# A change to a kernel

A Trainium2 kernel in raw Bass. Each change is traced through the code before it is run; then its result is given, and at the end why.

## The inputs

From the reference program:

~~~python
D_MODEL = 1024
BATCH = 1
SEQ = 512
DEPTH = 1
SSD_EXPAND = 2
SSD_D_INNER = SSD_EXPAND * D_MODEL
SSD_HEAD_DIM = 64
SSD_HEADS = SSD_D_INNER // SSD_HEAD_DIM
SSD_GROUPS = 4
SSD_HEADS_PER_GROUP = SSD_HEADS // SSD_GROUPS
SSD_STATE = 128
SSD_CONV = 4
SSD_CHUNK = 128
SSD_BC = SSD_GROUPS * SSD_STATE
SSD_XBC = SSD_D_INNER + 2 * SSD_BC
SSD_IN = SSD_D_INNER + SSD_XBC + SSD_HEADS
SGU_WIDTH = D_MODEL
SGU_GROUPS = 8
SGU_GROUP_DIM = SGU_WIDTH // SGU_GROUPS
SGU_CHUNK = 128
SGU_IN = 2 * SGU_WIDTH
N_BRANCH = 2
GATE_IN = N_BRANCH * D_MODEL
IN_COLS = SSD_IN + SGU_IN + GATE_IN
MIX_WIDTH = SSD_D_INNER + SGU_WIDTH
D_FF = 2816
FFN_CONV = 3
NORM_EPS = 1e-6
LN_EPS = 1e-5
kernel_name = "hybrid_ssd_sgu_convffn_block"
~~~

The reference program's inputs, by name, type and shape:

~~~text
x: float32 [1, 512, 1024]
norm1_w: float32 [1, 1024]
w_in: float32 [1, 1024, 9248]
b_gate: float32 [1, 2048]
conv_a_w: float32 [1, 4, 3072]
conv_a_b: float32 [1, 3072]
dt_bias: float32 [1, 32]
a_log: float32 [1, 32]
d_skip: float32 [1, 32]
ssd_norm_w: float32 [1, 2048]
uv_b: float32 [1, 2048]
v_ln_w: float32 [1, 1024]
v_ln_b: float32 [1, 1024]
w_spatial: float32 [1, 8, 128, 128]
b_spatial: float32 [1, 8, 128]
w_branch: float32 [1, 3072, 1024]
w_out: float32 [1, 1024, 1024]
norm2_w: float32 [1, 1024]
w_up: float32 [1, 1024, 5632]
conv_f_w: float32 [1, 3, 5632]
conv_f_b: float32 [1, 5632]
w_down: float32 [1, 2816, 1024]
final_norm_w: float32 [1024]
~~~

## The kernel

This version passes the check below. Parts that the changes do not touch are left out, as marked.

~~~python
from contextlib import ExitStack, contextmanager
import concourse.bass as bass
from concourse import mybir
F32 = mybir.dt.float32
F32R = mybir.dt.float32r
BF16 = mybir.dt.bfloat16
ALU = mybir.AluOpType
ACT = mybir.ActivationFunctionType
P = 128
W = 512
D = 1024
S = 512
NT = S // P
KD = D // P
DI = 2048
NH = 32
HD = 64
NG = 4
HG = NH // NG
SG = 8
FF = 2816
KF = FF // P
FC = KF // 2
NORM_EPS, LN_EPS = 1e-6, 1e-5
# ... lines 25 to 27 left out
Q_B, Q_C, Q_X0, Q_Z, Q_V, Q_U, Q_GB, Q_PB, Q_GA, Q_PA, Q_WO, Q_UP = 0, 1, 2, 3, 10, 12, 14, 16, 18, 20, 24, 26
Q_DOWN = Q_UP + FC
UNITS = 4 * Q_DOWN + KF
J_PAR, J_N1, J_DT, J_CUM, J_TOT, J_PART = 0, 1, 9, 10, 11, 12
J_SSD, SSD_JOBS = 16, 24
# ... lines 33 to 40 left out
A_HEAD = (2, 3, 4, 5, 6, 7, 8, 9)
A_XS = (10, 11, 12, 13)
A_YD, A_OFF, A_ST = (14, 16, 19, 22), (None, 17, 20, 23), (15, 18, 21, None)
C_CAW, C_CAB, C_N1, C_N2, C_SN, C_BS, C_CFB, C_CF2, C_CF0 = 0, 96, 120, 128, 136, 152, 160, 204, 256
class Steps:
    def __init__(self, eng, sem):
        self.eng, self.sem, self.base, self.k = eng, sem, 0, 0
    def mark(self, ins):
        ins.then_inc(self.sem, 1)
        self.k += 1
        return self.base + self.k
    def wait(self, value):
        self.eng.wait_ge(self.sem, value)
    def link(self, ins):
        self.wait(self.mark(ins))
    @contextmanager
    def loop(self, n, per):
        base = self.base + self.k
        with self.eng.Fori(0, n) as i:
            self.base, self.k = base + i * per, 0
            yield i
            assert self.k == per, f"steps of the body: {self.k}, not {per}"
        self.base, self.k = base + n * per, 0
def hybrid_block(nc, x, norm1_w, w_in, b_gate, conv_a_w, conv_a_b, dt_bias, a_log, d_skip,
                 ssd_norm_w, uv_b, v_ln_w, v_ln_b, w_spatial, b_spatial, w_branch, w_out,
                 norm2_w, w_up, conv_f_w, conv_f_b, w_down, final_norm_w, out):
    ds = bass.ds
# ... lines 68 to 74 left out
    with ExitStack() as ctx:
        def sb(name, shape, dt=F32, where=ctx):
            return where.enter_context(nc.sbuf_tensor(name, shape, dt))
        def sem(name):
            return ctx.enter_context(nc.semaphore(name))
        raw = sb("raw", [P, 2, 2, W])
        whi = sb("whi", [P, 4, 2, W], F32R)
        wlo = sb("wlo", [P, 4, 2, W], F32R)
        t1h = sb("t1h", [P, KD, S], F32R)
        t1l = sb("t1l", [P, KD, S], F32R)
        ident = sb("ident", [P, P])
        tri = sb("tri", [P, P])
        par = sb("par", [P, 344])
        convx = sb("convx", [P, 2, W + 4])
        rst = sb("rst", [P, 4 * NT])
# ... lines 90 to 99 stand in the diff
        prow = sb("prow", [P, 3, P], where=s0)
        s0.close()
        s1 = ExitStack()
        yy = sb("yy", [P, NT, DI], where=s1)
        s2 = ExitStack()
        bf = sb("bf", [P, NG, S], where=s2)
        cf = sb("cf", [P, NG, S], where=s2)
# ... lines 107 to 111 left out
        dif = sb("dif", [P, 2, NT, P], where=s2)
# ... lines 113 to 119 left out
        conv1 = sb("conv1", [P, 2, W], where=s2)
# ... lines 121 to 123 left out
        acum = sb("acum", [P, NT, NH], where=s2)
# ... lines 125 to 152 left out
        mg = sb("mg", [P, NT, D], where=s3)
# ... lines 154 to 168 left out
        conv2 = sb("conv2", [P, 4, W])
# ... lines 170 to 175 left out
        acc = ctx.enter_context(nc.psum_tensor("acc", [P, NT, W], F32))
        aux = ctx.enter_context(nc.psum_tensor("aux", [P, 4, W], F32))
# ... lines 178 to 182 left out
        acc_free = sem("acc_free")
        aux_ready = sem("aux_ready")
        aux_free = sem("aux_free")
# ... lines 186 to 188 left out
        prow_in = sem("prow_in")
# ... lines 190 to 196 left out
        squares = sem("squares")
        msq_ready = sem("msq_ready")
        rst_ready = sem("rst_ready")
        normed = sem("normed")
# ... lines 201 to 212 left out
        silu_ready = sem("silu_ready")
        cur_ready = sem("cur_ready")
        exp_ready = sem("exp_ready")
# ... lines 216 to 221 left out
        y_ready = sem("y_ready")
# ... lines 223 to 229 left out
        flo = sem("flo")
        fsilu = sem("fsilu")
        fconv = sem("fconv")
        fprod = sem("fprod")
# ... lines 234 to 239 left out
        T_X, T_UP = 8, 8 + 4 * NG
        block = ctx.enter_context(nc.Block())
        @block.sync
        def _(sp):
            def unit(q, p, halves):
                if not (isinstance(q, int) and 4 * q + p < 2):
                    sp.wait_ge(lo_ready, 4 * q + p - 1)
                for dst, src in halves:
                    sp.dma_start(dst, src).then_inc(loaded[p % 2], 16)
            def chunk(q, view, k0, col):
                for p in range(4):
# ... lines 251 to 256 stand in the diff
            with sp.Fori(0, NG - 1) as j:
                chunk(Q_Z + 2 * j, win_v, 0, Z0 + j * W)
                chunk(Q_Z + 1 + 2 * j, win_v, 0, X0 + W + j * W)
            chunk(Q_Z + 2 * (NG - 1), win_v, 0, Z0 + (NG - 1) * W)
            row = lambda a: a.rearrange("l n -> (l n)").partition_broadcast(P)
            sp.wait_ge(cur_ready, 2 * NG)
            sp.dma_start(uvb[:, :], row(uv_b)).then_inc(rows_in, 16)
            sp.dma_start(lnw[:, :], row(v_ln_w)).then_inc(rows_in, 16)
            sp.dma_start(lnb[:, :], row(v_ln_b)).then_inc(rows_in, 16)
# ... lines 266 to 293 left out
        def _(pool):
            st = Steps(pool, pool_steps)
            def lo(q, p):
                n = 4 * q + p
                pool.wait_ge(hi_ready, n + 1)
                nc.gpsimd.tensor_tensor(wlo[:, p, :, :], raw[:, p % 2, :, :], whi[:, p, :, :].bitcast(F32),
                                        ALU.subtract).then_inc(lo_ready, 1)
            n_root = [0]
            def root(i, lo=0, hi=NT):
                n_root[0] += 1
                pool.wait_ge(msq_ready, n_root[0])
                cut = slice(i * NT + lo, i * NT + hi)
                nc.gpsimd.tensor_tensor(rst[:, cut], msq[:, cut], minus_half[:, lo:hi], ALU.pow).then_inc(rst_ready, 1)
            for t, v in ((ident, 0.0), (tri, 1.0), (ones, 1.0), (convx, 0.0)):
                nc.gpsimd.memset(t[:], v).then_inc(consts, 1)
            nc.gpsimd.memset(minus_half[:, :], -0.5).then_inc(y_ready, 1)
            pool.wait_ge(y_ready, 1)
            pool.wait_ge(consts, 4)
            nc.gpsimd.affine_select(out=ident[:, :], in_=ident[:, :], compare_op=ALU.not_equal, fill=1.0,
# ... lines 313 to 319 stand in the diff
            for i in range(3):
                nc.gpsimd.affine_select(out=sel[:, :, :], in_=sel[:, :, :], compare_op=ALU.not_equal,
# ... lines 322 to 328 stand in the diff
                qz = Q_Z + 2 * j
                lo(qz + 1, 0)
                lo(qz + 1, 1)
                lo(qz + 1, 2)
                lo(qz + 1, 3)
                for c in range(NT):
                    g8 = ds(j * HG, HG)
                    if c < 3:
                        pool.wait_ge(xdt_ready, 4 * j + c + 1)
                        pool.wait_ge(aux_ready, J_SSD + SSD_JOBS * j + (A_ST[c - 1] + 1 if c else 0))
# ... lines 339 to 342 left out
                    if c in (1, 2):
# ... lines 344 to 346 left out
                        nc.gpsimd.tensor_tensor(sv, sv, etot[:, c, g8].unsqueeze(2).to_broadcast([P, HG, HD]),
                                                ALU.mult).then_inc(state_dec, 1)
                    if c:
                        pool.wait_ge(yt_ready, 3 * j + c)
                    else:
                        pool.wait_ge(aux_free, J_SSD + SSD_JOBS * j + A_YD[0] + 1)
                    pool.wait_ge(acc_free, 4 * qz + c + 1)
                    nc.gpsimd.tensor_tensor(yy[:, c, ds(j * W, W)], yt[:, :], zs[:, c, :],
                                            ALU.mult).then_inc(y_ready, 1)
                    lo(qz + 2, c)
            with pool.Fori(0, NG - 1) as j:
                group(j)
# ... lines 359 to 365 stand in the diff
                if t == 0:
                    pool.wait_ge(rows_in, 48)
# ... lines 368 to 373 stand in the diff
            root(3)
            with pool.Fori(0, FC - 1) as i:
                for p in range(4):
                    lo(Q_UP + 1 + i, p)
            for n in range(KF):
                lo(Q_DOWN + n // 4, n % 4)
            for t in range(NT):
                root(0, t, t + 1)
        @block.scalar
        def _(act):
            st = Steps(act, act_steps)
# ... lines 385 to 401 left out
            def conv_in(a, f, tile):
                act.wait_ge(acc_ready, 4 * a + f + 1)
                if not (isinstance(tile, int) and tile < 2):
                    act.wait_ge(conv_ready, tile - 1)
                nc.scalar.activation(convx[:, f % 2, 3:3 + W], acc[:, f, :], ACT.Copy).then_inc(acc_free, 1)
            def conv_silu(f, tile, dst):
                act.wait_ge(conv_ready, tile + 1)
                nc.scalar.activation(dst, conv1[:, f % 2, :], ACT.Silu).then_inc(silu_ready, 1)
            def conv_chunk(a, tile, dst, between):
                hi(a + 1, 0)
                hi(a + 1, 1)
                hi(a + 1, 2)
# ... lines 414 to 438 stand in the diff
                nc.scalar.activation(xn[:, t, :], xr[:, t, :], ACT.Square,
                                     accum_out=ssq[:, t:t + 1]).then_inc(squares, 1)
            act.dma_start(wdt[:, :, :], win_v[:, :, DT0:DT0 + NH]).then_inc(wdt_in, 16)
            act.dma_start(small[:, 0, :], dt_bias.rearrange("l n -> (l n)").partition_broadcast(P)).then_inc(small_in, 16)
# ... lines 443 to 450 stand in the diff
                if k in (3, 5, 7):
                    hi(Q_B, (k - 1) // 2)
            act.wait_ge(wdt_in, 16)
            nc.scalar.activation(wdth[:, :, :], wdt[:, :, :], ACT.Copy).then_inc(wdt_hi, 1)
            nothing = lambda where: None
            def decay_tables(where):
                if where == 0:
                    act.wait_ge(consts, 11)
                    act.wait_ge(aux_free, J_CUM + 1)
                    nc.scalar.activation(eac[:, :, :], acum[:, :, :], ACT.Exp).then_inc(cum_exp, 1)
                    act.wait_ge(cum_ready, 1)
                    nc.scalar.activation(etot[:, :, :], etot[:, :, :], ACT.Exp).then_inc(cum_exp, 1)
                    nc.scalar.activation(dsd[:, :, :], dsd[:, :, :], ACT.Exp).then_inc(cum_exp, 1)
# ... lines 464 to 469 stand in the diff
            conv_chunk(Q_B, 0, lambda f: bf[:, f, :], nothing)
            act.wait_ge(dt_pre, 1)
            nc.scalar.activation(dex[:, :, :], du[:, :, :], ACT.Exp).then_inc(dt_exp, 1)
            act.wait_ge(small_in, 48)
            st.link(nc.scalar.activation(small[:, 1, :], small[:, 1, :], ACT.Exp))
            act.wait_ge(dt_one, 1)
# ... lines 476 to 501 stand in the diff
                    if t == 0:
# ... lines 503 to 514 stand in the diff
                        current(j + 1, 0)
# ... lines 516 to 529 stand in the diff
                nc.scalar.activation(cut, cut, func).then_inc(done, 1)
            def activated(q, i, dst, func, done):
                for p in range(3):
                    hi(q + 1, p)
                for t in range(NT):
                    activate(q, t, i, dst, func, done)
                    if t == 2:
                        hi(q + 1, 3)
            GELU = ACT.Gelu_apprx_tanh
# ... lines 539 to 544 stand in the diff
            split_yb = lambda *ks: [aux_split(J_YB + k, t2h[:, k, :]) for k in ks]
            hi(Q_GB + 2, 0)
            hi(Q_GB + 2, 1)
            split_yb(0, 1)
# ... lines 549 to 595 left out
            for t in range(NT):
                act.wait_ge(acc_free, 4 * (Q_WO + 1) + t + 1)
                nc.scalar.activation(hn[:, t, :], hh[:, t, :], ACT.Square,
                                     accum_out=ssq[:, NT + t:NT + t + 1]).then_inc(squares, 1)
            def ffn(i, first=False):
# ... lines 601 to 612 left out
                for f in range(2):
                    act.wait_ge(fprod, 2 * i + f + 1)
                    nc.scalar.activation(fth[:, ds(2 * i + f, 1), :], conv2[:, 2 + f, :].unsqueeze(1),
                                         ACT.Copy).then_inc(fhi, 1)
            ffn(0, first=True)
            act.preload_act_table(ACT.Silu)
            with act.Fori(0, FC - 1) as i:
                ffn(i + 1)
            for n in range(4, KF):
# ... lines 622 to 628 stand in the diff
        def _(dve):
            st = Steps(dve, dve_steps)
            V = nc.vector
            tok = lambda ap: ap.unsqueeze(1).to_broadcast([P, NT, NH])
            v4 = lambda ap: ap.rearrange("p (t n) -> p t n", t=4)
            vh = lambda ap: ap.rearrange("p (h d) -> p h d", h=HG)
            heads = lambda ap: ap.unsqueeze(2).to_broadcast([P, HG, HD])
            flat = lambda ap: ap.rearrange("p t n -> p (t n)")
            causal = tri[:, :].unsqueeze(1).to_broadcast([P, 4, P])
            n_root = [0]
            def rsqrt(i, src, n, eps, wait=True):
                V.tensor_scalar(msq[:, i * NT:(i + 1) * NT], src, 1.0 / n, eps, ALU.mult,
                                ALU.add).then_inc(msq_ready, 1)
# ... lines 642 to 683 stand in the diff
            V.tensor_tensor(dpre[:, :, :], bank3(J_DT), tok(small[:, 0, :]), ALU.add).then_inc(aux_free, 1)
            dve.wait_ge(aux_free, J_DT + 1)
            V.scalar_tensor_tensor(du[:, :, :], dpre[:, :, :], -1.0, dpre[:, :, :], ALU.mult,
                                   ALU.min).then_inc(dt_pre, 1)
            dve.wait_ge(dt_exp, 1)
            V.tensor_scalar(du[:, :, :], dex[:, :, :], 1.0, None, ALU.add).then_inc(dt_one, 1)
            dve.wait_ge(dt_one, 1)
            st.link(V.scalar_tensor_tensor(dex[:, :, :], du[:, :, :], 1.0, dex[:, :, :], ALU.subtract, ALU.subtract))
            st.link(V.reciprocal(adt[:, :, :], du[:, :, :]))
# ... lines 693 to 702 left out
            src = acum[:, :, :].rearrange("p t (g h) -> p (t g) h", g=NG)
            for i in range(2):
                st.link(V.tensor_copy(parb[:, :, :], src))
                st.link(V.tensor_copy(part[:, :, i, :], parb[:, :, :]))
                ins = V.tensor_tensor(part[:, :, 2, :], src, part[:, :, i, :], ALU.subtract)
                if i == 0:
                    st.link(ins)
                    src = part[:, :, 2, :]
            ins.then_inc(part_ready, 1)
            dve.wait_ge(aux_ready, J_TOT + 1)
# ... lines 713 to 722 stand in the diff
                bank = lambda k: aux[:, (J_SSD + k) % 4, :]
                g8 = ds(HG * j, HG)
                def exponent(h):
# ... lines 726 to 734 stand in the diff
                def tokens(c):
                    dve.wait_ge(aux_ready, base + A_XS[c] + 1)
                    V.tensor_tensor(vh(xdt[:, c, :]), vh(bank(A_XS[c])), heads(dt[:, c, g8]),
                                    ALU.mult).then_inc(xdt_ready, 1)
                    V.tensor_tensor(vh(dx[:, c, :]), vh(bank(A_XS[c])), heads(small[:, 2, g8]),
                                    ALU.mult).then_inc(aux_free, 1)
                dve.wait_ge(aux_ready, base + A_BT + 1)
                V.tensor_copy(bt[:, :, :], v4(bank(A_BT))).then_inc(aux_free, 1)
                dve.wait_ge(aux_ready, base + A_CB + 1)
                V.tensor_tensor(cbm[:, :, :], v4(bank(A_CB)), causal, ALU.mult).then_inc(aux_free, 1)
# ... lines 745 to 754 left out
            def ssd_chunk(j, c):
                base = J_SSD + SSD_JOBS * j
                bank = lambda k: aux[:, (J_SSD + k) % 4, :]
# ... lines 758 to 761 left out
                if c:
# ... lines 763 to 766 left out
                    dve.wait_ge(aux_free, base + A_OFF[c] + 1)
                    V.tensor_tensor(yt[:, :], yt[:, :], dx[:, c, :], ALU.add).then_inc(yt_ready, 1)
                if c < NT - 1:
                    dve.wait_ge(aux_ready, base + A_ST[c] + 1)
                    if c:
                        dve.wait_ge(state_dec, 2 * j + c)
                        V.tensor_tensor(state[:, :], bank(A_ST[c]), state[:, :], ALU.add).then_inc(aux_free, 1)
                    else:
                        V.tensor_copy(state[:, :], bank(A_ST[c])).then_inc(aux_free, 1)
            with st.loop(NG - 1, 12) as j:
# ... lines 777 to 785 stand in the diff
            def biased(a, i, dst, bias, col):
                for t in range(NT):
                    dve.wait_ge(acc_ready, 4 * a + t + 1)
                    V.tensor_tensor(dst[:, t, ds(i * W, W)], acc[:, t, :], bias[:, ds(col + i * W, W)],
                                    ALU.add).then_inc(acc_free, 1)
            dve.wait_ge(rows_in, 48)
# ... lines 792 to 800 stand in the diff
                                ALU.mult).then_inc(aux_free, 1)
            for t in range(NT):
                dve.wait_ge(uv_act, NT + t + 1)
                for i in range(2):
                    last = st.mark(V.bn_stats(bns[:, t, i, :], vv[:, t, i * W:(i + 1) * W]))
                st.wait(last)
                st.link(V.bn_aggr(bna[:, t, :], bns[:, t, :, :].rearrange("p a b -> p (a b)")))
            rsqrt(2, bna[:, :, 1], 1, LN_EPS)
            for t in range(NT):
# ... lines 810 to 815 stand in the diff
            for g in range(SG):
                dve.wait_ge(aux_ready, J_MIX + g + 1)
                ug = uu[:, :, g * P:(g + 1) * P]
                V.scalar_tensor_tensor(ug, v4(aux[:, (J_MIX + g) % 4, :]), par[:, C_BS + g:C_BS + g + 1], ug,
                                       ALU.add, ALU.mult).then_inc(aux_free, 1)
            dve.wait_ge(gate_rows_in, 16)
            biased(Q_GB, 0, mg, bgt, D)
# ... lines 823 to 869 left out
            def residual(a, c, *tiles):
                for t in tiles or range(NT):
                    dve.wait_ge(acc_ready, 4 * a + t + 1)
                    cut = slice(c * W, (c + 1) * W)
                    V.tensor_tensor(hh[:, t, cut], acc[:, t, :], hh[:, t, cut], ALU.add).then_inc(acc_free, 1)
            dve.wait_ge(xr_again, 16)
            residual(Q_WO, 0)
            on_channels = lambda k: transposed(J_N2 + k, t1l[:, k, :], t1h[:, k, :], par[:, C_N2 + k:C_N2 + k + 1])
            for k in range(4):
                on_channels(k)
# ... lines 880 to 886 stand in the diff
                ins = V.tensor_scalar(diag[:, t * P:(t + 1) * P], ident[:, :], rst[:, 3 * NT + t:3 * NT + t + 1], None,
                                      ALU.mult)
            ins.then_inc(diag_ready, 1)
            dve.wait_ge(aux_ready, J_RB + 1)
            V.tensor_copy(rbc[:, :], aux[:, J_RB % 4, :]).then_inc(aux_free, 1)
            dve.wait_ge(aux_free, J_RB + 1)
            def ffn(i):
                a, tile = Q_UP + i, T_UP + 4 * i
                def scaled(f):
                    if f >= 2:
                        dve.wait_ge(conv_ready, tile + f - 1)
                    dve.wait_ge(acc_ready, 4 * a + f + 1)
# ... lines 899 to 923 stand in the diff
                    V.tensor_tensor(ftl[:, ds(2 * i + f, 1), :], conv2[:, 2 + f, :].unsqueeze(1),
                                    fth[:, ds(2 * i + f, 1), :].bitcast(F32), ALU.subtract).then_inc(flo, 1)
            ffn(0)
            with st.loop(FC - 1, 8) as i:
                ffn(i + 1)
            residual(Q_DOWN, 0)
            dve.wait_ge(fnw_in, 16)
# ... lines 931 to 940 stand in the diff
            MM = nc.tensor.matmul
            def unit(n, slot, first, last, a, acts, ks, kind, at=None):
                pe.wait_ge(lo_ready, n + 1)
                ah, al = acts
                for t in range(4):
                    if first and not (isinstance(a, int) and a == 0):
                        pe.wait_ge(acc_free, 4 * a + t - 3)
                    for r, k in enumerate(ks):
                        for i, (w, x) in enumerate(((whi, ah), (whi, al), (wlo, ah))):
                            flags = dict(start=first and r == 0 and i == 0, stop=last and r == 1 and i == 2)
                            if kind == "tokens":
                                ins = MM(acc[:, t, :], x[:, k, t * P:(t + 1) * P], w[:, slot, r, :], **flags)
                            elif kind == "channels":
                                ins = MM(acc[:, t, :], w[:, slot, r, t * P:(t + 1) * P], x[:, k, :], **flags)
                            else:
                                ins = MM(acc[:, t, :], w[:, slot, t // 2, r * 256 + t % 2 * P:r * 256 + t % 2 * P + P],
# ... lines 957 to 967 left out
            def job(n, k=None):
                if not (isinstance(n, int) and n < 4):
                    pe.wait_ge(aux_free, n - 3)
                return aux[:, (n if k is None else k) % 4, :]
            def turn(n, src, last_inc=aux_ready):
                bank = job(n)
                for t in range(NT):
                    ins = nc.tensor.transpose(bank[:, t * P:(t + 1) * P], src(t), ident[:, :])
                ins.then_inc(aux_ready, 1)
            t1, t2 = (t1h, t1l), (t2h, t2l)
            pe.wait_ge(consts, 6)
            pe.wait_ge(prow_in, 9 * 16)
# ... lines 980 to 987 stand in the diff
                    pe.wait_ge(wdt_lo, 1)
                    bank = job(J_DT)
                    for t in range(NT):
                        for k in range(KD):
                            for i, (x, w) in enumerate(((t1h, wdth), (t1l, wdth), (t1h, wdtl))):
                                ins = MM(bank[:, t * NH:(t + 1) * NH], x[:, k, t * P:(t + 1) * P], w[:, k, :],
                                         start=k == 0 and i == 0, stop=k == KD - 1 and i == 2)
                    ins.then_inc(aux_ready, 1)
            gemm(Q_B, Q_B, t1, "channels", raw_dt, parts=J_N1)
# ... lines 997 to 1002 left out
            def parts_over(p):
                if p == 0:
                    pe.wait_ge(part_ready, 1)
                    for g in range(NG):
                        bank = job(J_PART + g)
                        for t in range(NT):
                            ins = nc.tensor.transpose(bank[0:3 * HG, t * P:(t + 1) * P],
# ... lines 1010 to 1015 left out
            def decays(j):
                base = J_SSD + SSD_JOBS * j
                bank = lambda k: job(base + k, J_SSD + k)
# ... lines 1019 to 1021 left out
                def tokens(c):
                    b = bank(A_XS[c])
                    for f in range(4):
                        ins = nc.tensor.transpose(b[:, f * P:(f + 1) * P], xf[:, f, c * P:(c + 1) * P], ident[:, :])
                    ins.then_inc(aux_ready, 1)
                def between(p):
                    if p == 0:
                        pe.wait_ge(cur_ready, 2 * j + 2)
                        b = bank(A_BT)
                        for c in range(NT):
                            ins = nc.tensor.transpose(b[:, c * P:(c + 1) * P], bcur[:, c * P:(c + 1) * P], ident[:, :])
                        ins.then_inc(aux_ready, 1)
                        b = bank(A_CB)
                        for c in range(NT):
                            cc = slice(c * P, (c + 1) * P)
                            ins = MM(b[:, cc], bcur[:, cc], ccur[:, cc], start=True, stop=True)
                        ins.then_inc(aux_ready, 1)
                        head(0)
                        head(1)
                    elif p == 1:
                        for h in (2, 3, 4, 5):
                            head(h)
# ... lines 1044 to 1055 stand in the diff
                bank = lambda k: job(base + k, J_SSD + k)
                def between(c):
                    if c == 0:
                        pe.wait_ge(m_ready, HG * j + HG)
                        pe.wait_ge(xdt_ready, NT * j + NT)
                    b = bank(A_YD[c])
                    for h in range(HG):
                        cut = slice(h * HD, (h + 1) * HD)
                        ins = MM(b[:, cut], mm[:, h, c, :], xdt[:, c, cut], start=True, stop=True)
                    ins.then_inc(aux_ready, 1)
# ... lines 1066 to 1077 left out
            last = chunks(NG - 1)
# ... lines 1079 to 1145 left out
            for t in range(4):
                for n in range(KF - 4, KF):
                    if t == 0:
                        pe.wait_ge(lo_ready, 4 * Q_DOWN + n + 1)
                    for r in range(2):
                        k = 2 * (n - half) + r
                        for i, (w, x) in enumerate(((whi, fth), (whi, ftl), (wlo, fth))):
                            ins = MM(acc[:, t, :], x[:, k, t * P:(t + 1) * P], w[:, n % 4, r, :], start=False,
# ... lines 1154 to 1172 left out
~~~

## The check

Each version is built for the chip and then run in the instruction-level simulator with its race detector on. The run must end, and the outputs must be finite and agree with the reference within bounds. A version can fail by a data race, a semaphore race, a deadlock, NaN or inf, wrong values, a read of memory that it has not written, or a refusal by the build. The simulator fills memory that was never written with NaN and refuses most reads of bytes that still belong to an earlier tile.

## Change 1, to the kernel above

~~~diff
--- before.py
+++ after.py
@@ -90,10 +90,8 @@
         msq = sb("msq", [P, 4 * NT])
         minus_half = sb("minus_half", [P, NT])
         ssq = sb("ssq", [P, 3 * NT])
-        ssy = sb("ssy", [P, NT, NG])
         bns = sb("bns", [P, NT, 2, 6])
         bna = sb("bna", [P, NT, 2])
-        junk = sb("junk", [P, W], BF16)
         s0 = ExitStack()
         xr = sb("xr", [P, NT, D], where=s0)
         xn = sb("xn", [P, NT, D], where=s0)
@@ -251,6 +249,16 @@
                     unit(q, p, [(raw[:, p % 2, r, :], view[:, k0 + 2 * p + r, ds(col, W)]) for r in range(2)])
             for t in range(NT):
                 sp.dma_start(xr[:, t, :], x_v[:, t, :]).then_inc(x_in[t], 16)
+            sp.dma_start(prow[0:96, 0, :], conv_a_w.rearrange("l k (t p) -> (l k t) p", p=P)).then_inc(prow_in, 16)
+            sp.dma_start(prow[96:120, 0, :], conv_a_b.rearrange("l (t p) -> (l t) p", p=P)).then_inc(prow_in, 16)
+            sp.dma_start(prow[120:128, 0, :], norm1_w.rearrange("l (t p) -> (l t) p", p=P)).then_inc(prow_in, 16)
+            sp.dma_start(prow[0:8, 1, :], norm2_w.rearrange("l (t p) -> (l t) p", p=P)).then_inc(prow_in, 16)
+            sp.dma_start(prow[8:24, 1, :], ssd_norm_w.rearrange("l (t p) -> (l t) p", p=P)).then_inc(prow_in, 16)
+            sp.dma_start(prow[24:32, 1, :], b_spatial.rearrange("l g p -> (l g) p")).then_inc(prow_in, 16)
+            sp.dma_start(prow[32:76, 1, :], conv_f_b.rearrange("l (t p) -> (l t) p", p=P)).then_inc(prow_in, 16)
+            cfw = conv_f_w.rearrange("l k (t p) -> (l k t) p", p=P)
+            sp.dma_start(prow[76:120, 1, :], cfw[88:132, :]).then_inc(prow_in, 16)
+            sp.dma_start(prow[0:88, 2, :], cfw[0:88, :]).then_inc(prow_in, 16)
             chunk(Q_B, win_v, 0, B0)
             chunk(Q_C, win_v, 0, C0)
             chunk(Q_X0, win_v, 0, X0)
@@ -313,7 +321,10 @@
                                     base=0, pattern=[[-1, P]], channel_multiplier=1).then_inc(consts, 1)
             nc.gpsimd.affine_select(out=tri[:, :], in_=tri[:, :], compare_op=ALU.is_ge, fill=0.0,
                                     base=0, pattern=[[1, P]], channel_multiplier=-1).then_inc(consts, 1)
-            root(0)
+            for t in range(NT):
+                root(0, t, t + 1)
+            for p in range(4):
+                lo(Q_B, p)
             for t in (sel, acb):
                 nc.gpsimd.memset(t[:], 0.0).then_inc(consts, 1)
             pool.wait_ge(consts, 8)
@@ -322,7 +333,7 @@
                                         fill=1.0, base=-HG * i, pattern=[[-1, HG], [0, P]],
                                         channel_multiplier=1).then_inc(consts, 1)
                 pool.wait_ge(consts, 9 + i)
-            for q in range(Q_Z + 1):
+            for q in range(Q_C, Q_Z + 1):
                 for p in range(4):
                     lo(q, p)
             def group(j):
@@ -359,7 +370,6 @@
             group(NG - 1)
             for p in range(4):
                 lo(Q_U, p)
-            root(1)
             root(2)
             for t in range(NT):
                 pool.wait_ge(ln_ready, t + 1)
@@ -368,6 +378,7 @@
                 st.link(nc.gpsimd.tensor_tensor(vv[:, t, :], vv[:, t, :], lnw[:, :], ALU.mult))
                 nc.gpsimd.tensor_tensor(vv[:, t, :], vv[:, t, :], lnb[:, :], ALU.add).then_inc(v_ready, 1)
                 lo(Q_U + 1, t)
+            root(1)
             with pool.Fori(0, Q_UP + 1 - Q_GB) as i:
                 for p in range(4):
                     lo(Q_GB + i, p)
@@ -414,25 +425,15 @@
                 between(0)
                 conv_in(a, 0, tile)
                 conv_in(a, 1, tile + 1)
-                conv_silu(0, tile, dst(0))
                 between(1)
                 conv_in(a, 2, tile + 2)
+                conv_silu(0, tile, dst(0))
+                conv_in(a, 3, tile + 3)
                 conv_silu(1, tile + 1, dst(1))
-                conv_in(a, 3, tile + 3)
                 hi(a + 1, 3)
                 between(2)
                 conv_silu(2, tile + 2, dst(2))
                 conv_silu(3, tile + 3, dst(3))
-            act.dma_start(prow[0:96, 0, :], conv_a_w.rearrange("l k (t p) -> (l k t) p", p=P)).then_inc(prow_in, 16)
-            act.dma_start(prow[96:120, 0, :], conv_a_b.rearrange("l (t p) -> (l t) p", p=P)).then_inc(prow_in, 16)
-            act.dma_start(prow[120:128, 0, :], norm1_w.rearrange("l (t p) -> (l t) p", p=P)).then_inc(prow_in, 16)
-            act.dma_start(prow[0:8, 1, :], norm2_w.rearrange("l (t p) -> (l t) p", p=P)).then_inc(prow_in, 16)
-            act.dma_start(prow[8:24, 1, :], ssd_norm_w.rearrange("l (t p) -> (l t) p", p=P)).then_inc(prow_in, 16)
-            act.dma_start(prow[24:32, 1, :], b_spatial.rearrange("l g p -> (l g) p")).then_inc(prow_in, 16)
-            act.dma_start(prow[32:76, 1, :], conv_f_b.rearrange("l (t p) -> (l t) p", p=P)).then_inc(prow_in, 16)
-            cfw = conv_f_w.rearrange("l k (t p) -> (l k t) p", p=P)
-            act.dma_start(prow[76:120, 1, :], cfw[88:132, :]).then_inc(prow_in, 16)
-            act.dma_start(prow[0:88, 2, :], cfw[0:88, :]).then_inc(prow_in, 16)
             act.preload_act_table(ACT.Copy)
             for t in range(NT):
                 act.wait_ge(x_in[t], 16)
@@ -443,8 +444,6 @@
             act.dma_start(small[:, 1, :], a_log.rearrange("l n -> (l n)").partition_broadcast(P)).then_inc(small_in, 16)
             act.dma_start(small[:, 2, :], d_skip.rearrange("l n -> (l n)").partition_broadcast(P)).then_inc(small_in, 16)
             hi(Q_B, 0)
-            act.wait_ge(rst_ready, 1)
-            nc.scalar.activation(xn[:, NT - 1, :], xr[:, NT - 1, :], ACT.Copy, scale=rst[:, NT - 1:NT]).then_inc(normed, 1)
             act.wait_ge(aux_free, J_PAR + 1)
             for k in range(KD):
                 aux_split(J_N1 + k, t1h[:, k, :], par[:, C_N1 + k:C_N1 + k + 1])
@@ -464,6 +463,10 @@
                     for g in range(NG):
                         act.wait_ge(aux_ready, J_PART + g + 1)
                         nc.scalar.activation(acb[0:3 * HG, g, :], aux[0:3 * HG, (J_PART + g) % 4, :], ACT.Copy).then_inc(aux_free, 1)
+                elif where == 1:
+                    act.wait_ge(silu_ready, 8)
+                    current(0, 0)
+                    current(0, 1)
             def current(g, which):
                 src, dst = ((bf, bcur), (cf, ccur))[which]
                 nc.scalar.activation(dst[:, :].unsqueeze(1), src[:, ds(g, 1), :], ACT.Copy).then_inc(cur_ready, 1)
@@ -476,26 +479,19 @@
             nc.scalar.activation(dln[:, :, :], du[:, :, :], ACT.Ln).then_inc(dt_ln, 1)
             conv_chunk(Q_C, 4, lambda f: cf[:, f, :], nothing)
             conv_chunk(Q_X0, T_X, lambda f: xf[:, f, :], decay_tables)
-            act.wait_ge(silu_ready, 8)
-            current(0, 0)
-            current(0, 1)
             def decay(j, *hs):
                 for h in hs:
                     act.wait_ge(aux_free, J_SSD + SSD_JOBS * j + A_HEAD[h] + 1)
-                    last = st.mark(nc.scalar.activation(dif[:, h % 2, :, :], dif[:, h % 2, :, :], ACT.Relu, scale=-1.0))
-                st.wait(last)
-                for h in hs:
-                    nc.scalar.activation(dif[:, h % 2, :, :], dif[:, h % 2, :, :], ACT.Exp,
-                                         scale=-1.0).then_inc(exp_ready, 1)
+                    nc.scalar.activation(dif[:, h % 2, :, :], dif[:, h % 2, :, :], ACT.Exp).then_inc(exp_ready, 1)
             def beside_z(j):
                 a = Q_Z + 2 * j
                 hi(a + 1, 0)
+                act.preload_act_table(ACT.Exp)
                 decay(j, 0, 1)
                 hi(a + 1, 1)
                 decay(j, 2, 3)
-                decay(j, 4, 5)
                 hi(a + 1, 2)
-                decay(j, 6, 7)
+                decay(j, 4, 5, 6, 7)
                 act.preload_act_table(ACT.Silu)
                 for t in range(NT):
                     act.wait_ge(acc_ready, 4 * a + t + 1)
@@ -503,12 +499,7 @@
                         act.wait_ge(y_ready, 4 * j + 1)
                     nc.scalar.activation(zs[:, t, :], acc[:, t, :], ACT.Silu).then_inc(acc_free, 1)
                 hi(a + 1, 3)
-            def y_square(j, c):
-                act.wait_ge(y_ready, NT * j + c + 2)
-                act.wait_ge(squares, NT + NT * j + c)
-                nc.scalar.activation(junk[:, :], yy[:, c, ds(j * W, W)], ACT.Square,
-                                     accum_out=ssy[:, c, ds(j, 1)]).then_inc(squares, 1)
-            with st.loop(NG - 1, HG) as j:
+            with act.Fori(0, NG - 1) as j:
                 beside_z(j)
                 def between(where):
                     if where == 1:
@@ -516,14 +507,10 @@
                     elif where == 2:
                         act.wait_ge(aux_ready, J_SSD + SSD_JOBS * j + SSD_JOBS)
                         current(j + 1, 1)
-                    y_square(j, where)
                 conv_chunk(Q_Z + 1 + 2 * j, T_X + 4 + 4 * j, lambda f: xf[:, f, :], between)
-                y_square(j, 3)
             beside_z(NG - 1)
             for p in range(4):
                 hi(Q_V + 1, p)
-            for c in range(NT):
-                y_square(NG - 1, c)
             def activate(a, t, i, dst, func, done):
                 act.wait_ge(acc_free, 4 * a + t + 1)
                 cut = dst[:, t, ds(i * W, W)]
@@ -539,6 +526,12 @@
             for t in range(NT):
                 activate(Q_V, t, 0, vv, GELU, uv_act)
             activated(Q_V + 1, 1, vv, GELU, uv_act)
+            for t in range(NT):
+                act.wait_ge(y_ready, NT * NG + 1)
+                nc.scalar.activation(mg[:, 2 * (t % 2):2 * (t % 2) + 2, :].rearrange("p a n -> p (a n)"), yy[:, t, :],
+                                     ACT.Square, accum_out=ssq[:, NT + t:NT + t + 1]).then_inc(squares, 1)
+                if t == 1:
+                    act.wait_ge(squares, 2 * NT)
             with act.Fori(0, 2) as i:
                 activated(Q_U + i, i, uu, GELU, uv_act)
             activated(Q_GB, 0, mg, ACT.Sigmoid, g_act)
@@ -622,7 +615,7 @@
                 hi(Q_DOWN + n // 4, n % 4)
             for t in range(NT):
                 act.wait_ge(acc_free, 4 * (Q_DOWN + 1) + t + 1)
-                act.wait_ge(squares, 2 * NT + NT * NG + t)
+                act.wait_ge(squares, 3 * NT + t)
                 nc.scalar.activation(conv2[:, 0:2, :].rearrange("p a n -> p (a n)"), hh[:, t, :], ACT.Square,
                                      accum_out=ssq[:, 2 * NT + t:2 * NT + t + 1]).then_inc(squares, 1)
         @block.vector
@@ -642,42 +635,62 @@
                 n_root[0] += 1
                 if wait:
                     dve.wait_ge(rst_ready, n_root[0])
+            def rsqrt_tile(t, i):
+                V.tensor_scalar(msq[:, t:t + 1], ssq[:, i:i + 1], 1.0 / D, NORM_EPS, ALU.mult,
+                                ALU.add).then_inc(msq_ready, 1)
+                n_root[0] += 1
             n_hi = [0]
             def transposed(job, dst_l, dst_h, scale=1.0):
                 n_hi[0] += 1
                 dve.wait_ge(aux_hi, n_hi[0])
                 V.scalar_tensor_tensor(dst_l, aux[:, job % 4, :], scale, dst_h.bitcast(F32), ALU.mult,
                                        ALU.subtract).then_inc(aux_free, 1)
-            dve.wait_ge(squares, NT)
-            rsqrt(0, ssq[:, 0:NT], D, NORM_EPS)
-            for t in range(NT - 1):
+            for t in range(NT):
+                dve.wait_ge(squares, t + 1)
+                rsqrt_tile(t, t)
+                if t == NT - 1:
+                    dve.wait_ge(aux_ready, J_PAR + 1)
+                    last = st.mark(V.tensor_copy(par[:, 0:248], aux[:, 0, 0:248]))
+                    V.tensor_copy(par[:, 256:344], aux[:, 0, 256:344]).then_inc(aux_free, 1)
+                dve.wait_ge(rst_ready, t + 1)
                 V.tensor_scalar(xn[:, t, :], xr[:, t, :], rst[:, t:t + 1], None, ALU.mult).then_inc(normed, 1)
-            dve.wait_ge(aux_ready, J_PAR + 1)
-            st.link(V.tensor_copy(par[:, 0:248], aux[:, 0, 0:248]))
-            V.tensor_copy(par[:, 256:344], aux[:, 0, 256:344]).then_inc(aux_free, 1)
+            st.wait(last)
             dve.wait_ge(aux_free, J_PAR + 1)
             for k in range(KD):
                 transposed(J_N1 + k, t1l[:, k, :], t1h[:, k, :], par[:, C_N1 + k:C_N1 + k + 1])
             dve.wait_ge(wdt_hi, 1)
             V.tensor_tensor(wdtl[:, :, :], wdt[:, :, :], wdth[:, :, :].bitcast(F32), ALU.subtract).then_inc(wdt_lo, 1)
-            def conv(f, taps, wcols, bcol, dst):
-                off = 4 - taps
-                src = convx[:, f % 2, :]
-                st.link(V.tensor_scalar(dst, src[:, off:off + W], par[:, wcols[0]], par[:, bcol], ALU.mult, ALU.add))
-                for i in range(1, taps):
-                    ins = V.scalar_tensor_tensor(dst, src[:, off + i:off + i + W], par[:, wcols[i]], dst,
-                                                 ALU.mult, ALU.add)
-                    if i < taps - 1:
-                        st.link(ins)
+            class Conv:
+                def __init__(self, f, taps, wcols, bcol, dst, ready):
+                    self.f, self.taps, self.wcols, self.bcol, self.dst, self.ready = f, taps, wcols, bcol, dst, ready
+                    self.i = 0
+                def step(self):
+                    i, off = self.i, 4 - self.taps + self.i
+                    src = convx[:, self.f % 2, off:off + W]
+                    if i == 0:
+                        self.ready()
+                        ins = V.tensor_scalar(self.dst, src, par[:, self.wcols[0]], par[:, self.bcol], ALU.mult, ALU.add)
                     else:
+                        st.wait(self.last)
+                        ins = V.scalar_tensor_tensor(self.dst, src, par[:, self.wcols[i]], self.dst, ALU.mult, ALU.add)
+                    if i == self.taps - 1:
                         ins.then_inc(conv_ready, 1)
+                    else:
+                        self.last = st.mark(ins)
+                    self.i += 1
             def conv_a(a, f, tile, col):
-                dve.wait_ge(acc_free, 4 * a + f + 1)
-                if not (isinstance(tile, int) and tile < 2):
-                    dve.wait_ge(silu_ready, tile - 1)
-                conv(f, 4, [ds(C_CAW + 24 * i + col, 1) for i in range(4)], ds(C_CAB + col, 1), conv1[:, f % 2, :])
-            for f in range(4):
-                conv_a(Q_B, f, f, 16 + f)
+                def ready():
+                    dve.wait_ge(acc_free, 4 * a + f + 1)
+                    if not (isinstance(tile, int) and tile < 2):
+                        dve.wait_ge(silu_ready, tile - 1)
+                return Conv(f, 4, [ds(C_CAW + 24 * i + col, 1) for i in range(4)], ds(C_CAB + col, 1),
+                            conv1[:, f % 2, :], ready)
+            def conv_pair(a, f, tile, col):
+                two = [conv_a(a, f + i, tile + i, col + i) for i in range(2)]
+                for i in (0, 0, 1, 0, 1, 0, 1, 1):
+                    two[i].step()
+            conv_pair(Q_B, 0, 0, 16)
+            conv_pair(Q_B, 2, 2, 18)
             bank3 = lambda job: aux[:, job % 4, 0:P].rearrange("p (t h) -> p t h", t=NT)
             dve.wait_ge(aux_ready, J_DT + 1)
             dve.wait_ge(small_in, 48)
@@ -713,10 +726,10 @@
             V.tensor_copy(etot[:, :, :], bank3(J_TOT)).then_inc(aux_free, 1)
             dve.wait_ge(aux_free, J_TOT + 1)
             V.tensor_tensor(dsd[:, :, :], etot[:, :, :], acum[:, :, :], ALU.subtract).then_inc(cum_ready, 1)
-            for f in range(4):
-                conv_a(Q_C, f, 4 + f, 20 + f)
-            for f in range(4):
-                conv_a(Q_X0, f, T_X + f, f)
+            for f in (0, 2):
+                conv_pair(Q_C, f, 4 + f, 20 + f)
+            for f in (0, 2):
+                conv_pair(Q_X0, f, T_X + f, f)
             dve.wait_ge(cum_exp, 3)
             def beside_z(j):
                 base = J_SSD + SSD_JOBS * j
@@ -726,9 +739,10 @@
                     dve.wait_ge(aux_ready, base + A_HEAD[h] + 1)
                     if h >= 2:
                         dve.wait_ge(m_ready, HG * j + h - 1)
-                    V.tensor_tensor(dif[:, h % 2, :, :], v4(bank(A_HEAD[h])),
-                                    acum[:, :, ds(HG * j + h, 1)].to_broadcast([P, NT, P]),
-                                    ALU.subtract).then_inc(aux_free, 1)
+                    for c in range(NT):
+                        ins = V.tensor_scalar(dif[:, h % 2, c, :], bank(A_HEAD[h])[:, c * P:(c + 1) * P],
+                                              acum[:, c, ds(HG * j + h, 1)], 0.0, ALU.subtract, ALU.min)
+                    ins.then_inc(aux_free, 1)
                 def masked(h):
                     dve.wait_ge(exp_ready, HG * j + h + 1)
                     V.tensor_tensor(mm[:, h, :, :], dif[:, h % 2, :, :], cbm[:, :, :], ALU.mult).then_inc(m_ready, 1)
@@ -777,9 +791,9 @@
                 beside_z(j)
                 for c in range(3):
                     ssd_chunk(j, c)
-                for f in range(4):
-                    conv_a(Q_Z + 1 + 2 * j, f, T_X + 4 + 4 * j + f, 4 * j + 4 + f)
+                conv_pair(Q_Z + 1 + 2 * j, 0, T_X + 4 + 4 * j, 4 * j + 4)
                 ssd_chunk(j, 3)
+                conv_pair(Q_Z + 1 + 2 * j, 2, T_X + 4 + 4 * j + 2, 4 * j + 6)
             beside_z(NG - 1)
             for c in range(NT):
                 ssd_chunk(NG - 1, c)
@@ -792,9 +806,6 @@
             dve.wait_ge(y_ready, NT * NG + 1)
             with dve.Fori(0, 2) as i:
                 biased(Q_V + i, i, vv, uvb, D)
-            dve.wait_ge(squares, NT + NT * NG)
-            st.link(V.reduce_sum(ssq[:, NT:2 * NT], ssy[:, :, :], mybir.AxisListType.X))
-            rsqrt(1, ssq[:, NT:2 * NT], DI, NORM_EPS, wait=False)
             for i in range(2):
                 dve.wait_ge(aux_ready, J_WT + i + 1)
                 V.tensor_tensor(wst[:, 4 * i:4 * i + 4, :], v4(aux[:, (J_WT + i) % 4, :]), causal,
@@ -810,6 +821,8 @@
                 r = rst[:, 2 * NT + t:2 * NT + t + 1]
                 V.tensor_scalar(vv[:, t, :], vv[:, t, :], bna[:, t, 0:1], r, ALU.subtract,
                                 ALU.mult).then_inc(ln_ready, 1)
+            dve.wait_ge(squares, 2 * NT)
+            rsqrt(1, ssq[:, NT:2 * NT], DI, NORM_EPS, wait=False)
             with dve.Fori(0, 2) as i:
                 biased(Q_U + i, i, uu, uvb, 0)
             dve.wait_ge(uv_act, 4 * NT)
@@ -880,7 +893,7 @@
             residual(Q_WO + 1, 1)
             for k in range(4, KD):
                 on_channels(k)
-            dve.wait_ge(squares, 2 * NT + NT * NG)
+            dve.wait_ge(squares, 3 * NT)
             st.link(V.memset(ones2[:, :], 1.0))
             rsqrt(3, ssq[:, NT:2 * NT], D, NORM_EPS)
             for t in range(NT):
@@ -899,25 +912,35 @@
                     V.tensor_tensor(convx[:, f % 2, 3:3 + W], acc[:, f, :], rbc[:, :], ALU.mult).then_inc(acc_free, 1)
                 def conv_f(f):
                     col = 2 * i + f if f < 2 else KF + 2 * i + f - 2
-                    dve.wait_ge(acc_free, 4 * a + f + 1)
-                    if not isinstance(i, int):
-                        dve.wait_ge(flo if f >= 2 else fprod, 2 * i)
-                    conv(f, 3, [ds(C_CF0 + col, 1), ds(C_CF0 + 2 * KF + col, 1), ds(C_CF2 + col, 1)],
-                         ds(C_CFB + col, 1), conv2[:, f, :])
+                    def ready():
+                        dve.wait_ge(acc_free, 4 * a + f + 1)
+                        if not isinstance(i, int):
+                            dve.wait_ge(flo if f >= 2 else fprod, 2 * i)
+                    return Conv(f, 3, [ds(C_CF0 + col, 1), ds(C_CF0 + 2 * KF + col, 1), ds(C_CF2 + col, 1)],
+                                ds(C_CFB + col, 1), conv2[:, f, :], ready)
                 def product(f):
                     dve.wait_ge(conv_ready, tile + 2 + f + 1)
                     dve.wait_ge(fsilu, 2 * i + f + 1)
                     V.tensor_tensor(conv2[:, 2 + f, :], conv2[:, f, :], conv2[:, 2 + f, :],
                                     ALU.mult).then_inc(fprod, 1)
+                g0, g1, v0, v1 = (conv_f(f) for f in range(4))
                 scaled(0)
+                g0.step()
                 scaled(1)
-                conv_f(0)
+                g0.step()
+                g1.step()
+                g0.step()
+                g1.step()
                 scaled(2)
-                conv_f(1)
+                g1.step()
+                v0.step()
                 scaled(3)
-                conv_f(2)
+                v0.step()
+                v1.step()
+                v0.step()
+                v1.step()
                 product(0)
-                conv_f(3)
+                v1.step()
                 product(1)
                 for f in range(2):
                     dve.wait_ge(fhi, 2 * i + f + 1)
@@ -931,10 +954,9 @@
             for t in range(NT):
                 residual(Q_DOWN + 1, 1, t)
                 r = rst[:, t:t + 1]
-                dve.wait_ge(squares, 2 * NT + NT * NG + t + 1)
-                V.tensor_scalar(msq[:, t:t + 1], ssq[:, 2 * NT + t:2 * NT + t + 1], 1.0 / D, NORM_EPS, ALU.mult,
-                                ALU.add).then_inc(msq_ready, 1)
-                dve.wait_ge(rst_ready, n_root[0] + t + 1)
+                dve.wait_ge(squares, 3 * NT + t + 1)
+                rsqrt_tile(t, 2 * NT + t)
+                dve.wait_ge(rst_ready, n_root[0])
                 V.scalar_tensor_tensor(hh[:, t, :], hh[:, t, :], r, fnw[:, :], ALU.mult, ALU.mult).then_inc(final, 1)
         @block.tensor
         def _(pe):
@@ -980,8 +1002,14 @@
             for i, n in enumerate((P, 120, 88)):
                 ins = nc.tensor.transpose(aux[:, 0, i * P:i * P + n], prow[0:n, i, :], ident[0:n, 0:n])
             ins.then_inc(aux_ready, 1)
-            pe.wait_ge(normed, NT)
-            for k in range(KD):
+            banks = [job(J_N1 + k) for k in range(3)]
+            for t in range(NT):
+                pe.wait_ge(normed, t + 1)
+                for k, bank in enumerate(banks):
+                    ins = nc.tensor.transpose(bank[:, t * P:(t + 1) * P], xn[:, t, k * P:(k + 1) * P], ident[:, :])
+                    if t == NT - 1:
+                        ins.then_inc(aux_ready, 1)
+            for k in range(3, KD):
                 turn(J_N1 + k, lambda t: xn[:, t, k * P:(k + 1) * P])
             def raw_dt(p):
                 if p == 3:
@@ -1044,12 +1072,10 @@
                     elif p == 2:
                         head(6)
                         head(7)
+                    else:
                         pe.wait_ge(silu_ready, T_X + 4 * j + 4)
-                        tokens(0)
-                        tokens(1)
-                    else:
-                        tokens(2)
-                        tokens(3)
+                        for c in range(NT):
+                            tokens(c)
                 return between
             def chunks(j):
                 base = J_SSD + SSD_JOBS * j
~~~

### Trace

1. Hunks in order.
- `ssy` and `junk` are removed; the later SBUF tensors shift down by about 1 KiB.
- The nine `prow` DMAs move from ACT to SP.
- Pool: four per-tile `root(0, t, t + 1)`; `lo(Q_B, p)` goes ahead of the `sel`/`acb` memsets; `root(1)` moves after `root(2)`.
- ACT: `conv_chunk` is reordered; the `xn` tile 3 scale is removed; `current(0, *)` moves into `decay_tables` at `where == 1`; `decay` becomes one Exp; `y_square` is replaced by four Squares of `yy` into `mg`, counted on `squares`.
- DVE: `rsqrt_tile`; the `par` copies move inside the norm loop; convs become interleaved `Conv` steps; `exponent` becomes four `tensor_scalar`; `rsqrt(1)` moves; the thresholds on `squares` change.
- PE: the first three norm transposes go by token tile; `tokens` goes to `p == 3`.

2. First norm. ACT squares four tiles, so `squares` reaches 1 to 4. DVE at t waits `t + 1`, writes `msq[:, t:t+1]`, and Pool's root t+1 waits `msq_ready` t+1. DVE then waits `rst_ready` t+1 before overwriting `xn[:, t, :]`. ACT's Square wrote that tile as scratch, and the chain squares, msq, rst orders the two writes. Tile 3 now comes from DVE, so `normed` still reaches 4.

3. Does t = 3 block? DVE waits `aux_ready` J_PAR + 1 = 1. PE needs `consts` 6 and `prow_in` 144. The first comes before Pool's roots; the nine DMAs, now on SP, give 9 × 16 = 144. SP issues them after the `xr` loads and before any unit that waits on `lo_ready`, so nothing there holds them back.

4. The first `par` copy is marked but no longer waited for at once, and the second carries `aux_free`. ACT reads `par[:, C_N1 + k]` (columns 120 to 127, first copy) after `aux_free` 1. The Trainium skill calls the VectorE queue strict FIFO in its tensor engine page, which supports order of execution; the skill's DRAIN warning concerns a same-engine read, and for that DVE executes `st.wait(last)` before its own use of `par`. ACT's reading rests on in-order completion of two DVE writes. This is a small residual doubt.

5. PE banks: `job(1)`, `job(2)`, `job(3)` have n < 4 and no wait; they are banks 1, 2, 3, while `par` sits in bank 0. The t = 3 transposes give three increments of `aux_ready`, in job order. `turn(4)` then waits `aux_free` 1. No bank is shared.

6. Does Pool's `lo(Q_B, 3)` hold `sel` too long? It needs ACT's hi at k = 7, which needs PE transposes and DVE's `transposed` for the earlier jobs. None needs `sel` or `acb`; their first printed ACT wait, `consts` 11, is in the Q_X0 chunk. No cycle arises.

7. Root order. DVE issues tiles 1 to 4, then `rsqrt(2)` as 5, `rsqrt(1)` as 6, `rsqrt(3)` as 7, and final tiles 8 to 11. Pool does root(0) four times, root(2), root(1), root(3), then four: the same numbering. The index passed to each matches.

8. Convs. `conv_pair` steps 0,0,1,0,1,0,1,1 give four steps each; three marks per conv, twelve per chunk, matching `st.loop(NG - 1, 12)`. For tiles 0 and 1 the ACT order is `conv_in` 0, `conv_in` 1, both before `conv_in` 2 waits `conv_ready` 1. Pair 2 waits `silu_ready` 1 and 2; ACT issues `conv_silu(0)` before `conv_in(3)`, which waits `conv_ready` 2, met by the first pair. Then `conv_silu(1)` follows and frees buffer 1. A middle tile, 8: `conv_in` waits 7, from the previous chunk. The FFN has two marks for each of four convs, 8 as the loop states. Same-tensor steps wait on `self.last`.

9. `decay(4, 5, 6, 7)`: Exp of 4 increments `exp_ready`, DVE masks 4 and gives `m_ready`, `exponent(6)` waits for it at `HG * j + 5`, and ACT then meets `aux_free` for head 6. Each increment is on its own instruction, so progress continues. The clamp `min(x, 0)` equals the former negated Relu and Exp. `acum[:, c, ds(...)]` is a [P, 1] scalar, legal on DVE; one tensor input is in PSUM.

10. `decay_tables(1)` waits `silu_ready` 8: Q_B and Q_C gave 4 + 4, all earlier on ACT. PE's `tokens` at `p == 3` keeps jobs 10 to 13 after heads 2 to 9.

11. `mg` as scratch: ACT waits `y_ready` 17 (one from `minus_half` and 16 products), the same guard DVE uses before writing `vv`. The slice is 2 × 1024 = 2048, equal to `yy[:, t, :]`. DVE's later `biased(Q_GB, 0, mg, ...)` comes after its wait on `squares` 8, so the overwrite is ordered. The full overlay is in left-out lines.

12. The wait inside that loop: t = 2 rewrites `mg[:, 0:2]`, and the code has `if t == 1: act.wait_ge(squares, 2 * NT)`. What is the count there? The first norm gave 4. t = 0 makes it 5, t = 1 makes it 6. The wait asks for 8. The increments for 7 and 8 are the Squares at t = 2 and t = 3, which stand behind this wait on the same ACT queue.

13. Could another increment supply them? The removed `y_square` waited `NT + NT * j + c`, starting at 4 with nothing else counted, and the new thresholds agree: DVE waits 8 after these four, 12 after the `hn` Squares, and 12 + t + 1 for the last. The `hn` Squares come later on ACT too. No printed increment lies elsewhere, and a hidden one would make those thresholds meaningless.

14. Consequence: ACT stops with `squares` at 6. DVE reaches `dve.wait_ge(squares, 2 * NT)` and stops, at the latest, so `msq_ready` 6 never comes and Pool's `root(1)` stops. The run cannot end.

15. Ranking: the wait for 8 at count 6 is certain on every schedule. The `par` copy order and the unseen overlay under `mg` are only possibilities, and the former is covered by FIFO order. The expected result is a deadlock in ACT's Square loop over `yy`.

Verdict before the run: it deadlocks (chance of passing: 2 in 100).

### Result

The version deadlocked.

~~~text
DeadlockException: Deadlock detected!
simulate(): machine quiescent with 17 timeline(s) still parked — deadlock:
  core 0 I-1127: parked on SemWait { wait: SyncWait { sync_type: semaphore, id: 102, ant_name: Some("hi_ready"), wait_mode: sem_ge_imm, wait_value: Some(53), wait_reg: None }, receive_overhead_ns: 35 }
  core 0 I-1693: parked on SemWait { wait: SyncWait { sync_type: semaphore, id: 123, ant_name: Some("squares"), wait_mode: sem_ge_imm, wait_value: Some(8), wait_reg: None }, receive_overhead_ns: 4 }
  core 0 I-3213: parked on SemWait { wait: SyncWait { sync_type: semaphore, id: 123, ant_name: Some("squares"), wait_mode: sem_ge_imm, wait_value: Some(8), wait_reg: None }, receive_overhead_ns: 7 }
[cut]
~~~

## Trying a fix

Steps 12 to 14 found this fault. Two cut-message lines show `squares` awaited at 8, matching the ACT and DVE waits; `hi_ready` 53 is Pool's `lo(Q_U + 1, 0)`. The repair must count only the two Squares already issued: 4 + 2 = 6, or `NT + 2`.

~~~diff
--- before.py
+++ after.py
@@ -532,5 +532,5 @@
                                      ACT.Square, accum_out=ssq[:, NT + t:NT + t + 1]).then_inc(squares, 1)
                 if t == 1:
-                    act.wait_ge(squares, 2 * NT)
+                    act.wait_ge(squares, NT + 2)
             with act.Fori(0, 2) as i:
                 activated(Q_U + i, i, uu, GELU, uv_act)
~~~

At t = 1 the count is 6, so ACT goes on, and both halves of `mg` are finished before t = 2 and 3 rewrite them. DVE's 8, 12 and 13 to 16 then follow. The risk is in what the stall hid: `rsqrt(1)` with `wait=False` no longer has a later wait on `rst_ready` behind it, though Pool's units from `Q_GB` likely order its readers, and the interleaved FFN convolutions are now reached. Chance of passing: 80 in 100.

The patched version passed the check.

The pass confirms that waiting for 6 ends the stall and that no later fault shows in the simulator; it was not run on a chip. The patch cures the fault. The wait asks for one Square more than t = 2 needs, since t = 2 reuses only what t = 0 wrote; t = 3 needs both. The forecast's "no longer has a later wait on `rst_ready` behind it" is false: `rsqrt(3, ...)` waits for 7. That Pool's units order the readers was a guess at left-out lines.

## Why change 1 failed

The rule is from the code: an in-order engine must not wait for a count that only its own later instructions supply. Before the change, `y_square` waited for `NT + NT * j + c`, which is just the total of the Squares that ACT had already issued. A chip would be harmed too: the Trainium skill's page on hangs lists unsatisfiable semaphore waits as a cause (not run).

The trace in hindsight. Step 12 decided it, and the recount agrees.

Step 14 is false in "Pool's `root(1)` stops": `root(1)` follows the loop holding `lo(Q_U + 1, t)`, so Pool stops before it, at `lo(Q_U + 1, 0)`.

The patched version keeps the lines of the two `par` copies; the pass settles the doubt of step 4 for the simulator only.

The overlay under `mg` rested on left-out lines; it also stands in the patched version.

To carry over. When an engine waits on a semaphore that its own instructions raise, add up the increments it has already issued and those that other engines can supply without passing this wait, and check that the wait asks for no more.
